# A change to a kernel

A Trainium2 kernel in Tile. Each change is traced through the code before it is run; then its result is given, and at the end why.

## The inputs

From the reference program:

~~~python
D_MODEL = 1024
BATCH = 1
SEQ = 256
DEPTH = 1
N_MIXERS = 4
NORM_EPS = 1e-6
GLA_HEADS = 4
GLA_DK = D_MODEL // 2
GLA_DV = D_MODEL
GLA_RANK = 16
GLA_TAU = 16.0
GLA_CHUNK = 64
GLA_IN = 2 * GLA_DK + 2 * GLA_DV + GLA_RANK
RWKV_HEAD = 64
RWKV_HEADS = D_MODEL // RWKV_HEAD
RWKV_DECAY_RANK = 64
RWKV_A_RANK = 64
RWKV_GATE_RANK = 128
RWKV_GN_EPS = 64e-5
RWKV_SHIFT_MIXES = 6
SB_HEADS = 16
SB_HEAD_DIM = D_MODEL // SB_HEADS
SB_BLOCK = 128
ML_HEADS = 4
ML_DK = D_MODEL // 2
ML_DV = D_MODEL
ML_CHUNK = 64
ML_IN = 2 * ML_DK + 2 * ML_DV + 2 * ML_HEADS
FFN_DIM = 2816
CONV_WIDTH = 3
ATT_HEADS = 8
ATT_HEAD_DIM = 128
KV_LATENT = 256
IDX_HEADS = 8
IDX_DIM = 64
TOPK_MAX = 256
Q_BLOCK = 128
ATT_SCALE = ATT_HEAD_DIM ** -0.5
INDEX_SCALE = (IDX_HEADS ** -0.5) * (IDX_DIM ** -0.5)
DN_HEADS = 8
DN_DK = 128
DN_DV = 128
CONV_WIDTH_2 = 4
CHUNK = 64
N_GROUPS = 4
EXPERTS_PER_GROUP = 8
N_EXPERTS = N_GROUPS * EXPERTS_PER_GROUP
EXPERT_TOPK = 2
EXPERT_FF = 512
MOE_BLOCK = 128
def setup_inputs(seed=0):
    out = dict(first_inputs(seed))
    for name, value in second_inputs(seed + 1).items():
        if name != "x":
            out[name + "_2"] = value
    return out
def setup_inputs(seed=0):
    import zlib
    import numpy as np
    out = dict(_drawn_inputs(seed))
    spreads = {}
    factors = {'l0_gla_out_norm': 2.958,
     'l0_norm2': 2.858,
     'l0_ffn_conv_b': 2.822,
     'b_ada_2': 3.515,
     'kv_norm_g_2': 7.494,
     'dn_norm_g_2': 31.643}
    for name, (base, spread) in spreads.items():
        noise = np.random.default_rng([zlib.crc32(name.encode()), seed]).standard_normal(out[name].shape)
        drawn = base * np.exp(spread * noise) if base else spread * noise
        out[name] = jnp.asarray(drawn.astype(out[name].dtype))
    for name, factor in factors.items():
        out[name] = (out[name] * factor).astype(out[name].dtype)
    return out
~~~

## The kernel

This version passes the check below. Parts that the changes do not touch are left out, as marked.

~~~python
import itertools
from contextlib import ExitStack
import numpy as np
import concourse.bass as bass
import concourse.tile as tile
from concourse import mybir
F32 = mybir.dt.float32
F32R = mybir.dt.float32r
I32 = mybir.dt.int32
AF = mybir.ActivationFunctionType
ALU = mybir.AluOpType
AX = mybir.AxisListType.X
PSUM = bass.MemoryType.PSUM
DRAM = bass.MemoryType.DRAM
T, D = 256, 1024
FF = 2816
NE = 32
CAP = 64
NRAW, NHI, NLO = 6, 4, 4
N_WO, N_UP, DN_ADA = 5, 4, range(18)
BIG = 1e30
ALPHA = float(2.0 ** 0.25)
ATT_SCALE = 128.0 ** -0.5
IDX_SCALE = (8.0 ** -0.5) * (64.0 ** -0.5)
C_COLS = {}
# ... lines 26 to 28 left out
    same = (s // 64) == (t // 64)
# ... lines 30 to 44 left out
    for tb in range(2):
# ... lines 46 to 56 left out
CONST = constants()
N_KEEP = C_COLS["u16"][0]
V_SIZES = [("gcw", 66), ("ucw", 66), ("gcb", 22), ("ucb", 22), ("cvw", 96), ("c", 8), ("bada", 48), ("fn", 8), ("lg", 8),
           ("lb", 8)]
V_COLS = {}
# ... lines 62 to 65 left out
V_N = _o
R_NAMES = ["norm1", "out_norm", "norm2", "ln_g1", "ln_b1"]
R_N = len(R_NAMES) * 1024
S_SIZES = [("kvg", 256), ("dng", 128), ("alog", 8), ("dtb", 8)]
S_COLS = {}
# ... lines 71 to 74 left out
S_N = _o
def build(tc, I, out, dbg=None):
    nc = tc.nc
    with ExitStack() as ctx:
        _build(ctx, tc, nc, I, out, dbg or {})
def _build(ctx, tc, nc, I, out, dbg):
    pe, act, dve, pool = nc.tensor, nc.scalar, nc.vector, nc.gpsimd
    keep = ctx.enter_context(tc.tile_pool(name="keep", bufs=1))
    wp = ctx.enter_context(tc.tile_pool(name="wp", bufs=3))
    resp = ctx.enter_context(tc.tile_pool(name="resp", bufs=2))
    xsp = ctx.enter_context(tc.tile_pool(name="xsp", bufs=1))
    smp = ctx.enter_context(tc.tile_pool(name="smp", bufs=4))
    pm = ctx.enter_context(tc.tile_pool(name="pm", bufs=4, space=PSUM))
    ps = ctx.enter_context(tc.tile_pool(name="ps", bufs=4, space=PSUM))
    dp = ctx.enter_context(tc.tile_pool(name="dp", bufs=1, space=DRAM))
    def tap(name, ap):
        if name in dbg:
            nc.sync.dma_start(out=dbg[name], in_=ap)
    def bank(pool_=None, name="bank"):
        p = ps if pool_ is None else pool_
        return p.tile([128, 512], F32, tag="b", name=name)
    xres = resp.tile([128, 2, 1024], F32, tag="res", name="xres")
    cst = keep.tile([128, N_KEEP], F32, name="cst")
    rstk = ExitStack()
    rp = rstk.enter_context(tc.tile_pool(name="early", bufs=1, side="right", reuse_waits="tile"))
    cst2 = rp.tile([128, CONST.shape[1] - N_KEEP], F32, name="cst2")
    junks = ExitStack()
    junkp = junks.enter_context(tc.tile_pool(name="junkp", bufs=2, side="right", reuse_waits="tile"))
    adas = ExitStack()
    adap = adas.enter_context(tc.tile_pool(name="ada", bufs=1))
    gla = ExitStack()
    gp = gla.enter_context(tc.tile_pool(reuse_waits="tile", name="gla", bufs=1))
    def g4(shape, name):
        return gp.tile([128] + list(shape), F32, tag="g4", name=name, bufs=8)
# ... lines 109 to 115 left out
    mhalf = keep.tile([128, 32], F32, name="mhalf")
    pool.memset(mhalf, -0.5)
    vec = rp.tile([128, V_N], F32, name="vec")
    svec = rp.tile([128, S_N], F32, name="svec")
    def C(n):
        o, s = C_COLS[n]
        return cst[:, o:o + s] if o < N_KEEP else cst2[:, o - N_KEEP:o - N_KEEP + s]
    def V(n):
        o, s = V_COLS[n]
        return vec[:, o:o + s]
    def SV(n):
        o, s = S_COLS[n]
        return svec[:, o:o + s]
    ident = C("ident")
    def row(n, pl, eng=None, **kw):
        r = pl.tile([128, 1024], F32, name="row_" + n, **kw)
        i = R_NAMES.index(n)
        (eng or pool).dma_start(out=r, in_=I["rows"][i * 1024:(i + 1) * 1024].partition_broadcast(128))
        return r
    lo_last, hi_last, raw_last = [None], [None], [None]
    pins = []
    def wload(src, kn, cn):
        raw = wp.tile([128, kn, cn], F32, tag="raw", name="raw", bufs=NRAW)
        raw_last[0] = nc.sync.dma_start(out=raw, in_=src).ins
        lo = wp.tile([128, kn, cn], F32R, tag="lo", name="wlo", bufs=NLO)
        hi = wp.tile([128, kn, cn], F32R, tag="hi", name="whi", bufs=NHI)
        with ExitStack() as st:
            if pins:
                for i in pins.pop(0):
                    st.enter_context(tc.issue_after(i))
            hi_last[0] = act.activation(out=hi, in_=raw, func=AF.Copy).ins
            lo_last[0] = dve.tensor_tensor(out=lo, in0=raw, in1=hi.bitcast(F32), op=ALU.subtract).ins
        return hi, lo
    def kslice(w, k0, kn, c0, cn):
        return w[k0 * 128:(k0 + kn) * 128, c0:c0 + cn].rearrange("(k p) n -> p k n", p=128)
    mm_last = [None]
    def mm3(o, ah, al, bh, bl, start, stop, **kw):
        pe.matmul(o, lhsT=ah, rhs=bh, start=start, stop=False, **kw)
        pe.matmul(o, lhsT=ah, rhs=bl, start=False, stop=False, **kw)
        mm_last[0] = pe.matmul(o, lhsT=al, rhs=bh, start=False, stop=stop, **kw).ins
    def linB_(xs, w, c0, ncols, sink):
        xh, xl = xs
        for ct in range(-(-ncols // 256)):
# ... lines 159 to 169 left out
    def linA_(xs, w, K, c0, sink, head=1, tail=1, fine=1):
        xh, xl = xs
        KT = K // 128
        for ct in range(2):
            p = [bank(pm) for _ in range(2)]
            def part(tb, k0, kn, hi, lo, cs=slice(0, 512)):
                ts = slice(tb * 128, (tb + 1) * 128)
                for k in range(kn):
                    kk = k0 + k
                    mm3(p[tb][:, cs], xh[:, kk, ts], xl[:, kk, ts], hi[:, k, cs], lo[:, k, cs], kk == 0, kk == KT - 1, skip_group_check=fine > 1)
# ... lines 180 to 199 left out
    def turns(*gens):
        gens = list(gens)
        while gens:
            for g in list(gens):
                try:
                    next(g)
                    yield
                except StopIteration:
                    gens.remove(g)
    def run(*gens):
        for _ in turns(*gens):
            pass
    def linA(*a, **k):
        run(linA_(*a, **k))
    def linB(*a, **k):
        run(linB_(*a, **k))
    def xtile(slot, dt=F32, name="xt", shape=(8, 256)):
        return xsp.tile([128] + list(shape), dt, tag=f"x{slot}", name=name)
    def split_pair(h, l):
        return xtile(h, F32R, "xh"), xtile(l, F32R, "xl")
    def tsplit_block(src, tb, xs, scale=1.0, kqs=(0, 1)):
# ... lines 221 to 234 left out
    def rsqrt(ms, eps, n):
        a = smp.tile([128, n], F32, tag="rs_a", name="rs_a")
        r = smp.tile([128, n], F32, tag="rs_r", name="rs_r")
        dve.tensor_scalar(out=a, in0=ms, scalar1=eps, scalar2=None, op0=ALU.add)
        pool.tensor_tensor(out=r, in0=a, in1=mhalf[:, :n], op=ALU.pow)
        return r
    def junk():
        return junkp.tile([128, 516], F32, tag="junk", name="junk")
    def rms_stat(src, n, scale):
        if n <= 512:
            ms = smp.tile([128, 1], F32, tag="ms", name="ms")
            act.activation(out=junk()[:, :n], in_=src, func=AF.Square, scale=scale, accum_out=ms)
            return rsqrt(ms, 1e-6, 1)
        m2 = smp.tile([128, 2], F32, tag="ms2", name="ms2")
        for i in range(2):
            half_stat(m2, i, src[:, i * 512:(i + 1) * 512])
        return half_rms(m2)
    def half_stat(m2, i, src):
        act.activation(out=junk()[:, :512], in_=src, func=AF.Square, scale=1 / 32.0, accum_out=m2[:, i:i + 1])
    def half_rms(m2):
        a = smp.tile([128, 1], F32, tag="rs_a1", name="rs_a1")
        r = smp.tile([128, 1], F32, tag="rs_r1", name="rs_r1")
        dve.scalar_tensor_tensor(out=a, in0=m2[:, 0:1], scalar=1e-6, in1=m2[:, 1:2], op0=ALU.add, op1=ALU.add)
        pow_last[0] = pool.tensor_tensor(out=r, in0=a, in1=mhalf[:, :1], op=ALU.pow).ins
        return r
    xs1 = split_pair(0, 1)
    def norm_split(src, g, tmp, tb, xs, r):
        for c in range(2):
            cs = slice(c * 512, (c + 1) * 512)
            dve.scalar_tensor_tensor(out=tmp[:, cs], in0=src[:, cs], scalar=r, in1=g[c], op0=ALU.mult, op1=ALU.mult)
        return tsplit_block(tmp, tb, xs)
    n1h = n1[:, 0:512], n1[:, 512:1024]
    va = gp.tile([128, 2, 1024], F32, name="va")
    def sink_v(ct, tb, p):
        act.activation(out=va[:, tb, ct * 512:(ct + 1) * 512], in_=p, func=AF.Copy)
    gv = linA_(xs1, I["l0_gla_w_in"], 1024, 1024, sink_v, head=2)
    r1 = rms_stat(xres[:, 0], 1024, 1 / 32.0), rms_stat(xres[:, 1], 1024, 1 / 32.0)
    for tb in range(2):
# ... lines 273 to 279 left out
    condT = adap.tile([128, 8], F32, name="condT")
    ada_acc = {}
    modT = adap.tile([128, 6, 8], F32, name="modT")
    def ada(m, kk):
        raw = wp.tile([128, 1024], F32, tag="raw", name="raw_a", bufs=NRAW)
        nc.sync.dma_start(out=raw, in_=I["w_ada_2"][0][kk * 128:(kk + 1) * 128, m * 1024:(m + 1) * 1024])
        if kk == 0:
            ada_acc[m] = adap.tile([128, 1024], F32, tag="ada", name="ada_acc")
        acc = ada_acc[m]
        with tc.issue_after(lo_last[0]):
            cs = condT[:, kk:kk + 1]
            if kk == 0:
                dve.tensor_scalar(out=acc, in0=raw, scalar1=cs, scalar2=None, op0=ALU.mult)
            else:
                dve.scalar_tensor_tensor(out=acc, in0=raw, scalar=cs, in1=acc, op0=ALU.mult, op1=ALU.add)
        if kk == 7:
# ... lines 296 to 310 left out
    def adas_():
        while ada_todo:
            ada(*ada_todo.pop(0))
            yield
    ada_gen = adas_()
    def ada_with(g):
        for _ in g:
            next(ada_gen, None)
            yield
    rowscr = dp.tile([9, 1024], F32, name="rowscr")
    ro = adap.tile([128, 9, 8], F32, name="ro")
    gbt = keep.tile([128, 2, 8], F32, name="gbt")
    sh1_, sc1_, gt1_, sh2_, sc2_, gt2_ = (modT[:, m] for m in range(6))
    def rows_out(n0, n):
        p = bank()
        pe.transpose(p[0:n * 8, 0:128], ro[:, n0:n0 + n].rearrange("p n j -> p (n j)"), ident)
        oT = adap.tile([n * 8, 128], F32, name=f"oT{n0}")
        dve.tensor_copy(out=oT, in_=p[0:n * 8, 0:128])
        pool.dma_start(out=rowscr[n0:n0 + n].rearrange("n (j c) -> (n j) c", j=8), in_=oT)
    def rows_a():
        dve.scalar_tensor_tensor(out=ro[:, 0], in0=sc1_, scalar=1.0, in1=V("fn"), op0=ALU.add, op1=ALU.mult)
        dve.tensor_scalar(out=ro[:, 1], in0=V("fn"), scalar1=ALPHA, scalar2=None, op0=ALU.mult)
        dve.tensor_copy(out=ro[:, 2], in_=sh1_)
        rows_out(0, 3)
    def rows_b():
        dve.tensor_scalar(out=ro[:, 3], in0=gt1_, scalar1=1.0, scalar2=None, op0=ALU.add)
        dve.tensor_scalar(out=ro[:, 4], in0=gt2_, scalar1=1.0, scalar2=None, op0=ALU.add)
        dve.scalar_tensor_tensor(out=ro[:, 5], in0=sc2_, scalar=1.0, in1=V("lg"), op0=ALU.add, op1=ALU.mult)
        dve.scalar_tensor_tensor(out=ro[:, 6], in0=sc2_, scalar=1.0, in1=V("lb"), op0=ALU.add, op1=ALU.mult)
        dve.tensor_tensor(out=ro[:, 6], in0=ro[:, 6], in1=sh2_, op=ALU.add)
        dve.tensor_scalar(out=ro[:, 7], in0=V("lg"), scalar1=ALPHA, scalar2=None, op0=ALU.mult)
        dve.tensor_scalar(out=ro[:, 8], in0=V("lb"), scalar1=ALPHA, scalar2=None, op0=ALU.mult)
        dve.tensor_copy(out=gbt, in_=ro[:, 5:7])
        rows_out(3, 6)
    def spread(src, n, ct, p=None):
        more, p = p is not None, bank() if p is None else p
        for j in range(4):
            r = n * 8 + ct * 4 + j
            pe.matmul(p[:, j * 128:(j + 1) * 128], lhsT=ident[0:src.shape[0], r:r + 1].to_broadcast([src.shape[0], 128]), rhs=src,
                      start=not more, stop=not more, skip_group_check=more)
        return p
    def spread_to(out, src, n):
        for ct in range(2):
            act.activation(out=out[:, ct * 512:(ct + 1) * 512], in_=spread(src, n, ct), func=AF.Copy)
        return out
    def scrow(src, name, pl, **kw):
        r = pl.tile([128, 1024], F32, name=name, **kw)
        pool.dma_start(out=r, in_=src.partition_broadcast(128))
        return r
    with gla:
        w = I["l0_gla_w_in"]
        wup = gp.tile([17, 512], F32, name="wup")
# ... lines 363 to 365 left out
        al = gp.tile([32, 256], F32, name="al")
# ... lines 367 to 369 left out
        def sink_q(ct, p):
            act.activation(out=qT[:, ct * 2:ct * 2 + 2], in_=p, func=AF.Copy, scale=128.0 ** -0.5)
        def sink_k(ct, p):
            hs = slice(ct * 2, ct * 2 + 2)
            act.activation(out=kT[:, hs], in_=p, func=AF.Copy)
            for t in (en, ed):
                dve.tensor_tensor(out=t[:, hs], in0=t[:, hs], in1=kT[:, hs], op=ALU.mult)
        def sink_r(ct, tb, p):
            s = slice(ct * 512, (ct + 1) * 512)
            g = gp.tile([128, 512], F32, tag="gr", name="gr", bufs=2)
            act.activation(out=g, in_=p, func=AF.Silu)
            dve.tensor_tensor(out=og[tb][:, s], in0=og[tb][:, s], in1=g, op=ALU.mult)
            if ct == 0:
                tsplit_block(og[tb], tb, xs2, kqs=(0,))
# ... lines 384 to 390 left out
        for tb in range(2):
# ... lines 392 to 395 left out
        for tb in range(2):
# ... lines 397 to 425 left out
        after = mm_last[0]
        scT = g4([2, 4, 128], "scT")
        ket = g4([2, 4, 128], "ket")
        for tb in range(2):
# ... lines 430 to 442 left out
        S = [None] * 4
        msq = [smp.tile([128, 4], F32, tag="gms", name="gms", bufs=2) for _ in range(2)]
        og = []
        for tb in range(2):
            og.append(g4([1024], "og"))
            for h in range(4):
                vs = slice(h * 256, (h + 1) * 256)
                o = bank()[:, 0:256]
                first = tb == 0
                pe.matmul(o, lhsT=scT[:, tb, h], rhs=va[:, tb, vs], start=True, stop=False, skip_group_check=True)
                for half in range(2):
                    n = tb * 2 + half
# ... lines 455 to 458 left out
                    if n < 3:
                        sp = bank()[:, 0:256]
                        pe.matmul(sp, lhsT=ket[rs, tb, h], rhs=va[rs, tb, vs], start=True, stop=True)
                        sn = gp.tile([128, 256], F32, tag=f"S{h}", name=f"S{h}", bufs=2)
# ... lines 463 to 471 left out
        for tb in range(2):
            tsplit_block(og[tb], tb, xs2, kqs=(1,))
    x1 = resp.tile([128, 2, 1024], F32, tag="res", name="x1")
    def sink_res(xin, xout, m2, more=None):
        def f(ct, tb, p):
            s = slice(ct * 512, (ct + 1) * 512)
            dve.tensor_tensor(out=xout[:, tb, s], in0=p, in1=xin[:, tb, s], op=ALU.add)
            half_stat(m2[tb], ct, xout[:, tb, s])
            if more:
                more(tb, s)
        return f
    def ms2s():
        return [smp.tile([128, 2], F32, tag="ms2", name="ms2") for _ in range(2)]
# ... lines 485 to 489 left out
    scr = [[dp.tile([8 * 16512], F32, name=f"scr{i}{hg}") for hg in range(2)] for i in range(2)]
    xs3 = split_pair(0, 1)
    hst = ExitStack()
    hp_ = hst.enter_context(tc.tile_pool(reuse_waits="tile", name="hrow", bufs=1))
    with tc.tile_pool(reuse_waits="tile", name="ffn", bufs=2) as fp:
# ... lines 495 to 497 left out
        for tb in range(2):
            ia, iv = norm_split(x1[:, tb], n2h, fp.tile([128, 1024], F32, tag="xn", name="xn2"), tb, xs3, r2[tb])
# ... lines 500 to 506 left out
        hh = fp.tile([128, 22, 256], F32R, name="hh", bufs=1)
        hl = fp.tile([128, 22, 256], F32R, name="hl", bufs=1)
# ... lines 509 to 514 left out
        def conv(p, c, ch, cw, cb, o):
            wv = V(cw).rearrange("p (j c) -> p j c", j=3)
            act.activation(out=o, in_=p[:, c], func=AF.Identity, scale=wv[:, 2, ch:ch + 1], bias=V(cb)[:, ch:ch + 1])
            dve.scalar_tensor_tensor(out=o[:, 1:], in0=p[:, c, :255], scalar=wv[:, 1, ch:ch + 1], in1=o[:, 1:],
                                     op0=ALU.mult, op1=ALU.add)
            dve.scalar_tensor_tensor(out=o[:, 2:], in0=p[:, c, :254], scalar=wv[:, 0, ch:ch + 1], in1=o[:, 2:],
                                     op0=ALU.mult, op1=ALU.add)
        for i in range(11):
            gu = {}
            def sink(nm, cw, cb):
                def f(ct, p):
                    o = fp.tile([128, 2, 256], F32, tag=nm, name=nm)
                    for c in range(2):
                        conv(p, c, i * 2 + c, cw, cb, o[:, c])
                    gu[nm] = o
                return f
# ... lines 531 to 539 left out
        xp = resp.tile([128, 2, 1024], F32, tag="res", name="xp")
        h1 = [fp.tile([128, 1024], F32, tag="xn", name=f"h1{i}") for i in range(2)]
        m2xp = ms2s()
        def scaled(tb, s):
            dve.tensor_tensor(out=h1[tb][:, s], in0=xp[:, tb, s], in1=sc1[:, s], op=ALU.mult)
# ... lines 545 to 558 left out
        for tb in range(2):
# ... lines 560 to 567 left out
    def sink_z(ct, tb, p):
        zv = ytok[tb].rearrange("p (h t) -> p h t", h=8)[:, ct * 4:ct * 4 + 4]
        act.activation(out=zv, in_=h4(p), func=AF.Silu)
        pool.tensor_tensor(out=zv, in0=zv, in1=SV("dng")[:, None, :].to_broadcast([128, 4, 128]), op=ALU.mult)
# ... lines 572 to 576 left out
        for tb in range(2):
# ... lines 578 to 582 left out
    dst = dstk.enter_context(tc.tile_pool(reuse_waits="tile", name="second", bufs=1))
    dnk = ExitStack()
    dnp = dnk.enter_context(tc.tile_pool(reuse_waits="tile", name="dn", bufs=1))
    sbc = ExitStack()
    sb = sbc.enter_context(tc.tile_pool(reuse_waits="tile", name="idx", bufs=1))
    def q4(shape=(128, 4, 256), name="q4", bufs=1):
        return sb.tile(list(shape), F32, tag=name, name=name, bufs=bufs)
    cqk = [dst.tile([128, 8, 256], F32, tag="cq", name="cqk0")]
    ytok = [dnp.tile([128, 1024], F32, name=f"ytok{i}") for i in range(2)]
    bc4 = lambda ap: ap[:, :, None].to_broadcast([128, 4, 128])
    mg = resp.tile([128, 2, 1024], F32, tag="res", name="mg")
    g1_ = dst.tile([128, 2, 1024], F32, name="g1_")
    def sink_g(t):
        def f(ct, tb, p):
            act.activation(out=t[:, tb, ct * 512:(ct + 1) * 512], in_=p, func=AF.Tanh, scale=0.5)
        return f
    def sink_b(t, fin):
        def f(ct, tb, p):
            g = t[:, tb, ct * 512:(ct + 1) * 512]
            dve.scalar_tensor_tensor(out=g, in0=g, scalar=1.0, in1=p, op0=ALU.add, op1=ALU.mult)
            if fin:
                dve.tensor_tensor(out=g, in0=g, in1=g1_[:, tb, ct * 512:(ct + 1) * 512], op=ALU.add)
        return f
    kidx = sb.tile([128, 256], F32, name="kidx")
    smT = sb.tile([128, 256], F32, name="smT")
    def sink_sm(ct, p):
        act.activation(out=kidx[0:64], in_=p[0:64, 0], func=AF.Copy)
        act.activation(out=smT[64:96], in_=p[64:96, 0], func=AF.Copy)
    linB(xsh, I["wsm"], 0, 128, sink_sm)
    pool.dma_start(out=kidx[64:128], in_=kidx[0:64])
    smt = sb.tile([128, 2, 24], F32, name="smt")
    p = bank()
    for tb in range(2):
# ... lines 616 to 622 left out
        for tb in range(2):
# ... lines 624 to 627 left out
    for tb in range(2):
        r = rms_stat(pv[:, tb], 256, 1 / 16.0)
        dve.scalar_tensor_tensor(out=kv[:, tb], in0=pv[:, tb], scalar=r, in1=SV("kvg"), op0=ALU.mult, op1=ALU.mult)
    kvh = dst.tile([128, 2, 256], F32R, name="kvh")
    kvl = dst.tile([128, 2, 256], F32R, name="kvl")
# ... lines 633 to 635 left out
        for tb in range(2):
# ... lines 637 to 641 left out
    wi = sb.tile([128, 2, 8], F32, name="wi")
    dve.tensor_scalar(out=wi, in0=smt[:, :, 0:8], scalar1=IDX_SCALE, scalar2=None, op0=ALU.mult)
    mb = []
    for tb in range(2):
        Sk = 128 * (tb + 1)
        acc = sb.tile([128, 256], F32, tag="iacc", name="iacc", bufs=2)
        for h in range(8):
# ... lines 649 to 651 left out
            rl = sb.tile([128, 256], F32, tag="rl", name="rl", bufs=3)
# ... lines 653 to 659 left out
        v0 = sb.tile([128, 256], F32, tag="tkv", name="tkv", bufs=2)
        v1 = sb.tile([128, 256], F32, tag="tkv", name="tkw", bufs=2)
# ... lines 662 to 665 left out
        for it in range(8):
            m8 = sb.tile([128, 8], F32, tag="m8", name="m8", bufs=2)
            dve.max(out=m8, in_=v0[:, :Sk])
            dve.match_replace(out=v0[:, :Sk], in_to_replace=m8, in_values=v0[:, :Sk], imm_value=-3e38)
        m = dst.tile([128, 256], F32, tag="mb", name="mb", bufs=2)
# ... lines 671 to 673 left out
    cqk.append(xtile(0, name="cqk1"))
    cvs = xtile(1, name="cvs")
    def dn_conv(hg, *others):
        cv = {"q": cqk[hg][:, 0:4], "k": cqk[hg][:, 4:8], "v": cvs[:, hg * 4:hg * 4 + 4]}
        ssq = smp.tile([128, 2, 2, 4], F32, tag="ssq", name="ssq", bufs=2)
# ... lines 679 to 705 left out
        def allc():
            for g in convs:
                yield from g
        return cv, ssq, turns(allc(), *others)
    def s16(name, n=8):
        return dst.tile([128, 2, n], F32, name=name)
    b8 = lambda ap: ap[:, None, :].to_broadcast([128, 2, 8])
    av, bv = smt[:, :, 8:16], smt[:, :, 16:24]
    za = sb.tile([128, 2, 8], F32, name="za")
    zb = sb.tile([128, 2, 8], F32, name="zb")
# ... lines 716 to 721 left out
    ea = sb.tile([128, 8], F32, name="ea")
# ... lines 723 to 725 left out
    be = s16("be")
# ... lines 727 to 729 left out
    GG = s16("GG", 16)
    p = bank()
    pv = p[:, 0:32].rearrange("p (t c) -> p t c", t=2)
    for tb in range(2):
# ... lines 734 to 736 left out
    G, GL = GG[:, :, 0:8], GG[:, :, 8:16]
# ... lines 738 to 742 left out
    wr = sb.tile([128, 8, 36], F32, name="wr")
    pool.dma_start(out=wr, in_=I["wr"].rearrange("(k p) n -> p k n", p=128))
    wgb = [keep.tile([128, 8, 36], F32, name="wg"), sb.tile([128, 8, 36], F32, name="wb")]
    wgs = sb.tile([128, 2, 36], F32, name="wgs")
    wst = keep.tile([128, 2, 36], F32, name="wst")
# ... lines 748 to 757 left out
    sb = sbc.enter_context(tc.tile_pool(reuse_waits="tile", name="dnb", bufs=1))
    def dtile(shape, name, bufs=1):
        return sb.tile([128] + list(shape), F32, tag=name, name=name, bufs=bufs)
    def turned(src):
        p = bank()
        for h in range(4):
            pe.transpose(h4(p)[:, h], src[:, h:h + 1].to_broadcast([128, 128]), ident)
        return p
    def dn_prep_a(hg, cv, ssq):
# ... lines 767 to 769 left out
        rqk = smp.tile([128, 2, 2, 4], F32, tag="rqk", name="rqk", bufs=2)
# ... lines 771 to 775 left out
        bk = smp.tile([128, 2, 4], F32, tag="bk", name="bk", bufs=2)
        kg = smp.tile([128, 2, 4], F32, tag="kg", name="kg", bufs=2)
        kt_ = smp.tile([128, 2, 4], F32, tag="kt", name="kt", bufs=2)
# ... lines 779 to 781 left out
        AT = dtile((2, 4, 128), "AT")
        qkT = dst.tile([128, 2, 4, 128], F32, tag="qkT", name="qkT", bufs=2)
        gl = smp.tile([128, 2, 4, 2], F32, tag="gl", name="gl", bufs=2)
        for tb in range(2):
# ... lines 786 to 815 left out
        W = dtile((512,), "am", 2)[0:64, 0:256].rearrange("p (a b) -> p a b", a=16)
# ... lines 817 to 825 left out
    def dn_prep_b(hg, d, others, n):
# ... lines 827 to 829 left out
        TT = dtile((2, 4, 128), "TT")
# ... lines 831 to 833 left out
        for tb in range(2):
# ... lines 835 to 847 left out
        for tb in range(2):
# ... lines 849 to 853 left out
        for l in (4, 5):
# ... lines 855 to 859 left out
            for tb in range(2):
                am = dtile((4, 128), "am", 2)
                pool.tensor_tensor(out=am, in0=AT[:, tb], in1=C(f"m{l}")[:, None, :].to_broadcast([128, 4, 128]), op=ALU.mult)
                X = dtile((4, 128), "X", 2)
# ... lines 864 to 869 left out
            for tb in range(2):
                X = Xs[tb]
# ... lines 872 to 880 left out
        for tb in range(2):
# ... lines 882 to 886 left out
    def dn_chunks(hg, d):
# ... lines 888 to 890 left out
        for n in range(4):
# ... lines 892 to 902 left out
            if n < 3:
# ... lines 904 to 907 left out
                if n == 0:
                    dve.tensor_copy(out=Sn, in_=pSv)
                else:
                    dve.tensor_tensor(out=Sn, in0=St, in1=bc4(gl[:, tb, :, half]), op=ALU.mult)
                    dve.tensor_tensor(out=Sn, in0=Sn, in1=pSv, op=ALU.add)
            def inter(start):
                for h in range(4):
                    pe.matmul(pov[rs, h], lhsT=qd[:, h, n * 64:(n + 1) * 64], rhs=St[:, h], start=start and h == 0, stop=False, skip_group_check=True)
            if tb == 1:
                inter(True)
            if half == 1:
                for h in range(4):
                    pe.matmul(pov[:, h], lhsT=qkT[:, tb, h], rhs=vn[:, h], start=tb == 0 and h == 0, stop=tb == 1, skip_group_check=True)
                if tb == 0:
                    inter(False)
            if n < 3:
                St = Sn
            if half == 1:
# ... lines 926 to 929 left out
                ms = smp.tile([128, 4], F32, tag="ms4", name="ms4", bufs=2)
                dve.tensor_reduce(out=ms, in_=jv, op=ALU.add, axis=AX)
                dve.tensor_scalar(out=ms, in0=ms, scalar1=1 / 128.0, scalar2=1e-6, op0=ALU.mult, op1=ALU.add)
                rr = smp.tile([128, 4], F32, tag="rr4", name="rr4", bufs=2)
# ... lines 934 to 943 left out
    qa = dst.tile([128, 8, 256], F32, tag="cq", name="qa")
    def sink_qa(ct, p):
        act.activation(out=qa[:, ct * 2:ct * 2 + 2], in_=p, func=AF.Copy)
    kth, vat = [], []
    def kv_():
        wuk, wuv = (I[n][0].rearrange("h (k p) d -> p (h k) d", p=128) for n in ("w_uk_2", "w_uv_2"))
        for hp in range(4):
            if hp % 2 == 0:
                hi, lo = wload(wuk[:, hp * 4:hp * 4 + 8], 8, 128)
                kth.append(dst.tile([128, 4, 256], F32, tag="qkT", name="kth", bufs=2))
# ... lines 954 to 964 left out
        for ct in range(2):
# ... lines 966 to 968 left out
            for tb in range(2):
# ... lines 970 to 975 left out
                yield
    def more():
        yield from linA_(xsh, w, 1024, 7000, sink_g(g1_))
        yield from linB_(xsh, w, 0, 1024, sink_qa)
        yield from kv_()
    g1 = more()
    dn_prep_b(1, d1, g1, NB1)
    dn_chunks(1, d1)
    run(g1)
    ydn = split_pair(3, 0)
    for tb in range(2):
# ... lines 987 to 992 left out
    pre = ctx.enter_context(tc.tile_pool(reuse_waits="tile", name="pre", bufs=1, side="right"))
    rowsT = pre.tile([48, 128], F32, name="rowsT")
    pool.dma_start(out=rowsT, in_=rowscr[3:9].rearrange("n (j c) -> (n j) c", j=8))
    sbc = ExitStack()
    sb = sbc.enter_context(tc.tile_pool(reuse_waits="tile", name="att", bufs=1))
    plist = []
    ahead = []
    for pr in range(NE // 2):
        for nm in ("w_gate_2", "w_up_2"):
            for kk in range(4):
                plist.append((pr, nm, kk, I[nm][0, 2 * pr:2 * pr + 2, kk * 256:(kk + 1) * 256, :].rearrange("e (p k) n -> p e (k n)", k=2)))
        for q in ([pr - 1] if pr and pr != MID + 1 else []) + ([pr] if pr in (MID, NE // 2 - 1) else []):
            for kk in range(4):
                plist.append((q, "w_down_2", kk, I["w_down_2"][0].rearrange("e r n -> (e r) n")[2 * q * 512:(2 * q + 2) * 512, kk * 256:(kk + 1) * 256].rearrange("(q p) n -> p q n", p=128)))
        ahead.append(len(plist))
    plist.insert(FIRST, plist.pop(EP))
    ahead[0] = max(ahead[0], FIRST + 1)
    lohi = [(wp, t, NLO) for i in range(NLO) for t in ("lo", "hi")]
    ring = [("pf", "half", 1)] + [(wp, "raw", NRAW)] * RA + lohi[:RB] + [(wp, "raw", NRAW)] * (NRAW - RA) + lohi[RB:]
    pf, pe_, res_ = ("pf", "pf", NPF), (pre, "pe", NPE), (resp, "res", 2)
    x_ = [(xsp, f"x{i}", 1) for i in range(4)]
    big = [(k - 100, t) for k, t in enumerate([pe_] * NPE + [x_[3], x_[0]] + [pf] * (NPF - 1))] + [(k - 50, t) for k, t in enumerate([x_[1], x_[2], pf, res_])]
    half = [(k - 80, t) for k, t in enumerate(ring)]
    cyc = []
    for i in range(len(plist)):
        if i == FIRST:
            cyc.append((("pf", "early", 2),) * 2)
            continue
        big.sort(key=lambda t: t[0])
        if big[0][0] <= half[1][0]:
            cyc.append(big.pop(0)[1])
            big.append((i, cyc[-1]))
        else:
            cyc.append((half.pop(0)[1], half.pop(0)[1]))
            half += [(i, t) for t in cyc[-1]]
    ends = sorted(range(4), key=lambda n: max(i for i, t in enumerate(cyc) if t == x_[n]))
    wt = {}
    cnt = [0]
    piece_last = [None]
    def load(d, s):
        with tc.issue_after(piece_last[0]) if piece_last[0] else ExitStack():
            piece_last[0] = nc.sync.dma_start(out=d, in_=s).ins
    def wpiece(n=1):
        for _ in range(n):
            if cnt[0] == len(plist):
                return
            pr, nm, kk, src = plist[cnt[0]]
            slot = cyc[cnt[0]]
            cnt[0] += 1
            fm = "p (q n) -> p q n"
            if len(slot) == 2:
                for e, (pl, tg, bf) in enumerate(slot):
                    pl = mp if pl == "pf" else pl
                    t = pl.tile([128, 1024], F32, tag=tg, name="wmoe", bufs=bf)
                    d, s = (t, src[:, e]) if nm != "w_down_2" else (t.rearrange(fm, q=4), src[:, e * 4:e * 4 + 4])
                    load(d, s)
                    wt[pr, nm, kk, e] = t
            else:
                pl, tg, bf = slot
                pl = mp if pl == "pf" else pl
                t = pl.tile([128, 2, 1024], F32, tag=tg, name="wmoe", bufs=bf)
                if nm != "w_down_2":
                    load(t, src)
                elif cnt[0] < len(plist):
                    load(t.rearrange("p e (q n) -> p (e q) n", q=4), src)
                else:
                    for h in range(2):
                        for e in range(2):
                            load(t[:, e, h * 512:h * 512 + 512].rearrange("p (q n) -> p q n", q=2), src[:, e * 4 + 2 * h:e * 4 + 2 * h + 2])
                for e in range(2):
                    wt[pr, nm, kk, e] = t[:, e]
    yatt = xtile(1, F32R, "yatth"), sb.tile([128, 8, 256], F32R, name="yattl")
    def att_p(tb, hp):
# ... lines 1066 to 1075 left out
        mx = smp.tile([128, 2], F32, tag="mx", name="mx")
        dve.tensor_reduce(out=mx, in_=s, op=ALU.max, axis=AX)
        dve.tensor_scalar(out=mx, in0=mx, scalar1=-1.0, scalar2=None, op0=ALU.mult)
        sums = smp.tile([128, 2], F32, tag="sums", name="sums")
# ... lines 1080 to 1106 left out
    for st in steps:
        pend.append(st + (att_p(*st),))
        if len(pend) == AHD:
            att_y(*pend.pop(0))
    for t in pend:
        att_y(*t)
    tap("yatt_h", yatt[0].bitcast(F32))
    tap("yatt_l", yatt[1].bitcast(F32))
    for _ in linA_(ydn, I["w_br_dn_2"][0], 1024, 0, sink_b(g1_, False)):
        if cnt[0] < NPE:
            wpiece()
# ... lines 1118 to 1124 left out
    mp = ctx2.enter_context(tc.tile_pool(reuse_waits="tile", name="moe", bufs=2))
    xsm = split_pair(1, 2)
    for tb in range(2):
        tsplit_block(mg[:, tb], tb, xsm, scale=0.5)
    gt1 = spread_to(mp.tile([128, 1024], F32, name="gt1", tag="xg", bufs=1), rowsT, 0)
    gbi = mp.tile([128, 2, 4, 2], F32, name="gbi", bufs=1)
    for n in range(2):
        pool.dma_start(out=gbi[:, n], in_=rowscr[5 + n].rearrange("(q p k) -> p q k", q=4, k=2))
    def mt(shape, name):
        return mp.tile([128] + list(shape), F32, name=name, bufs=1)
    lst = [smp.tile([128, 4, 6], F32, tag="bnst", name="bnst") for _ in range(2)]
    v3 = resp.tile([128, 2, 1024], F32, tag="res", name="v3")
    v3T = mp.tile([128, 8, 256], F32, tag="pf", name="v3T", bufs=NPF)
    plg = [bank() for _ in range(2)]
    late = []
    def sink_o(c, tb, p):
# ... lines 1141 to 1149 left out
        for q in range(c, c + n, 256):
            dve.bn_stats(out=lst[tb][:, q // 256], in_=v3[:, tb, q:q + 256])
        def more():
            p = bank()
            pv = p.rearrange("p (k t) -> p k t", k=4)
            for i, k in enumerate(ks):
                pe.transpose(pv[:, i], v3[:, tb, k * 128:(k + 1) * 128], ident)
            act.activation(out=v3T[:, ks[0]:ks[-1] + 1, tb * 128:(tb + 1) * 128], in_=pv[:, 0:len(ks)], func=AF.Copy)
            yield 1
            for k in ks:
                pe.matmul(plg[tb][:, 0:36], lhsT=v3T[:, k, tb * 128:(tb + 1) * 128], rhs=wgb[0][:, k], start=k == 0, stop=k == 7)
# ... lines 1161 to 1168 left out
    def lstat(st):
        mvv = smp.tile([128, 2], F32, tag="bnmv", name="bnmv")
        dve.bn_aggr(out=mvv, in_=st)
        return mvv[:, 0:1], rsqrt(mvv[:, 1:2], 1e-5, 1)
# ... lines 1173 to 1181 left out
    def route(tb):
        m, r = lstat(lst[tb])
        nm = smp.tile([128, 1], F32, tag="nm", name="nm")
# ... lines 1185 to 1204 left out
        if tb:
            pe.matmul(p[:, 0:32], lhsT=C("ones"), rhs=sel[:, 0], start=True, stop=False)
        i = pe.matmul(p[:, 0:32], lhsT=C("lall"), rhs=sel[:, tb], start=tb == 0, stop=True)
        dve.scalar_tensor_tensor(out=pos[:, tb], in0=sel[:, tb], scalar=-1000.0, in1=p[:, 0:32], op0=ALU.mult, op1=ALU.add)
        return i.ins
    def onehots(pr, tb):
        return dve.tensor_tensor(out=dms[pr][:, tb], in0=pos[:, tb, 2 * pr:2 * pr + 2, None].to_broadcast([128, 2, 64]),
                                 in1=C("io64")[:, None, :].to_broadcast([128, 2, 64]), op=ALU.is_equal).ins
    def pick(p, pr, f4, tb):
        for f in range(4):
            ff = f4 * 4 + f
            pe.matmul(p[:, f * 128:(f + 1) * 128], lhsT=n3[:, tb, (ff // 2) * 256 + ff % 2:(ff // 2) * 256 + 256:2], rhs=dms[pr][:, tb].rearrange("p e c -> p (e c)"),
                      start=tb == 0 and f == 0, stop=tb == 1, skip_group_check=True)
    dms = {0: mp.tile([128, 2, 2, 64], F32, tag="dm", name="dm", bufs=1)}
    picked = [bank() for _ in range(2)]
# ... lines 1220 to 1247 left out
    def gather(pr):
        if pr:
            dms[pr] = mp.tile([128, 2, 2, 64], F32, tag="dm", name="dm", bufs=1)
            for tb in range(2):
                onehots(pr, tb)
        dm = dms[pr]
        xg = mp.tile([128, 8, 128], F32, tag="xg", name="xg", bufs=1)
        for f4 in range(2):
            p = picked[f4] if pr == 0 else bank()
            pv = p.rearrange("p (k t) -> p k t", k=4)
            for tb in range(2 if pr else 0):
                pick(p, pr, f4, tb)
            for f in range(4):
                ff = f4 * 4 + f
                act.activation(out=xg[:, ff], in_=pv[:, f], func=AF.Identity, scale=gbi[:, 0, ff // 2, ff % 2:ff % 2 + 1],
                               bias=gbi[:, 1, ff // 2, ff % 2:ff % 2 + 1])
        if pr == 0:
            with tc.issue_after(idm):
                gates()
        dg = dm
        for tb in range(2):
            dve.tensor_tensor(out=dg[:, tb], in0=dm[:, tb], in1=Gm[:, tb, 2 * pr:2 * pr + 2, None].to_broadcast([128, 2, 64]), op=ALU.mult)
        p = bank()
        pv = p[:, 0:256].rearrange("p (k t) -> p k t", k=2)
        for tb in range(2):
            pe.transpose(pv[:, tb], dg[:, tb].rearrange("p e c -> p (e c)"), ident)
        cT = mp.tile([128, 2, 128], F32, tag="cT", name="cT", bufs=3)
        act.activation(out=cT, in_=pv, func=AF.Copy)
        return xg, cT
    NP = NE // 2
    xg, cT = gather(0)
    gov = mt([2, 32], "gov")
    dve.tensor_scalar(out=gov, in0=pos, scalar1=CAP - 1000.0, scalar2=None, op0=ALU.is_ge)
# ... lines 1281 to 1285 left out
    novi = mp.tile([1, 1], I32, name="novi", bufs=1)
    dve.tensor_copy(out=novi, in_=p[0:1, 0:1])
    dve.tensor_tensor(out=gov, in0=gov, in1=Gm, op=ALU.mult)
    normT = mp.tile([16, 128], F32, name="normT", bufs=1)
    pool.dma_start(out=normT, in_=I["rows"][3072:5120].rearrange("(q c) -> q c", q=16))
    def overflow():
        def wdyn(nm, kk, rows, shape, e):
            t = mp.tile([128] + shape, F32, tag="xg", name="wdyn", bufs=1)
            pool.dma_start(out=t, in_=I[nm][0, bass.ds(e, 1), kk * rows:(kk + 1) * rows, :].rearrange("o (k p) n -> p (o k) n", p=128))
            return t
        nover = nc.values_load(novi[0:1, 0:1], min_val=0, max_val=1024)
        with tc.If(nover > 0):
            with tc.For_i(0, NE, 1) as e:
                for tb in range(2):
                    a = hst_[0][:, 0]
                    for nm in ("w_gate_2", "w_up_2"):
                        gu = bank()
                        for kk in range(4):
                            t = wdyn(nm, kk, 256, [2, 512], e)
                            for k in range(2):
# ... lines 1306 to 1308 left out
                                hk = mp.tile([128, 128], F32, tag="ye", name="hk")
                                act.activation(out=hk, in_=p[:, 0:128], func=AF.Identity, scale=gbt[:, 0, f:f + 1], bias=gbt[:, 1, f:f + 1])
                                pe.matmul(gu, lhsT=hk, rhs=t[:, k], start=f == 0, stop=f == 7)
                        if nm == "w_gate_2":
                            act.activation(out=a, in_=gu, func=AF.Silu)
                        else:
                            dve.tensor_tensor(out=a, in0=a, in1=gu, op=ALU.mult)
                    p = bank()
# ... lines 1317 to 1326 left out
                    for ct, cs in enumerate(halves):
                        a = hst_[0][:, 0]
                        dve.scalar_tensor_tensor(out=a, in0=py[ct], scalar=gov[:, tb, bass.ds(e, 1)], in1=gt2[:, cs], op0=ALU.mult, op1=ALU.mult)
                        pe.matmul(yps[tb][ct], lhsT=ident, rhs=a, start=False, stop=False, skip_group_check=True)
    fst = [smp.tile([128, 4, 6], F32, tag="bnst", name="bnst") for _ in range(2)]
    hst_ = []
    def early(name):
        return mp.tile([128, 1024], F32, tag="early", name=name, bufs=2)
    def gate_up(pr, xg):
        gps = {}
        for nm in ("w_gate_2", "w_up_2"):
            p = bank()
            for k in range(8):
                for e in range(2):
                    es = slice(e * 64, e * 64 + 64)
                    pe.matmul(p[es], lhsT=xg[:, k, es], rhs=wt[pr, nm, k // 2, e][:, (k % 2) * 512:(k % 2) * 512 + 512], start=k == 0, stop=k == 7)
            gps[nm] = p
        if pr == 0:
            hst_.append(early("hsT").rearrange("p (a n) -> p a n", a=2))
        hs_ = hst_[0][:, 0]
        act.activation(out=hs_, in_=gps["w_gate_2"], func=AF.Silu)
        dve.tensor_tensor(out=hs_, in0=hs_, in1=gps["w_up_2"], op=ALU.mult)
        return hs_
    def turn(hs_, last=False):
        p = bank()
        pv = p.rearrange("p (k t) -> p k t", k=4)
        for k in range(4):
            pe.transpose(pv[:, k], hs_[:, k * 128:(k + 1) * 128], ident)
        hT = mp.tile([128, 4, 128], F32, tag="xg", name="hT", bufs=1) if last else h4(hst_[0][:, 1])
        act.activation(out=hT, in_=pv, func=AF.Copy)
        return hT
    def down(pr, hT, cT):
        last = pr == NP - 1
        def combine(c, ye):
            for tb in range(2):
                yq = yps[tb][c // 2][:, c % 2 * 256:c % 2 * 256 + 256]
                pe.matmul(yq, lhsT=cT[:, tb], rhs=ye, start=pr == 0 and c % 2 == 0, stop=last, skip_group_check=True)
                if last:
                    dve.bn_stats(out=fst[tb][:, c], in_=yq)
        ye = None
        for c in range(4):
            yp = bank()
            for k in range(4):
                for e in range(2):
                    es = slice(e * 64, e * 64 + 64)
                    i = pe.matmul(yp[es, 0:256], lhsT=hT[:, k, es], rhs=wt[pr, "w_down_2", c, e][:, k * 256:(k + 1) * 256], start=k == 0, stop=k == 3)
            if ye is not None:
                with tc.issue_after(i.ins):
                    combine(c - 1, ye)
            ye = mp.tile([128, 256], F32, tag="ye", name="ye")
            dve.tensor_tensor(out=ye, in0=yp[:, 0:256], in1=gt2[:, c * 256:(c + 1) * 256], op=ALU.mult)
        combine(3, ye)
    todo = None
    for pr in range(NP):
        last = pr == NP - 1
        while cnt[0] < ahead[pr]:
            wpiece()
        if last:
# ... lines 1385 to 1387 left out
        hs_, cT_ = gate_up(pr, xg), cT
        if not last and pr != MID:
            xg, cT = gather(pr + 1)
        if pr == 1:
            yps = [[bank(pm) for _ in range(2)] for _ in range(2)]
            gt2 = spread_to(early("gt2"), rowsT, 1)
        if pr == RES:
            for ct in range(2):
                pa = spread(rowsT, 4, ct)
                for tb in range(2):
                    spread(rowsT, 5, ct, yps[tb][ct])
                    for q in range(0, 512, 256):
                        ax = mp.tile([128, 256], F32, tag="ye", name="ax")
                        dve.tensor_tensor(out=ax, in0=n3[:, tb, ct * 512 + q:ct * 512 + q + 256], in1=pa[:, q:q + 256], op=ALU.mult)
                        pe.matmul(yps[tb][ct][:, q:q + 256], lhsT=ident, rhs=ax, start=False, stop=False, skip_group_check=True)
        nxt = turn(hs_, True) if last else None
        if todo is not None:
            down(*todo)
        todo = pr, nxt if last else turn(hs_), cT_
        if pr == MID or last:
            down(*todo)
            todo = None
        if pr == MID:
            overflow()
            xg, cT = gather(pr + 1)
    mrs = [lstat(fst[tb]) for tb in range(2)]
    fin = xtile(ends[1], name="fin", shape=(2, 1024))
    for tb in range(2):
        v = fin[:, tb]
        for ct, cs in enumerate(halves):
            dve.scalar_tensor_tensor(out=v[:, cs], in0=yps[tb][ct], scalar=mrs[tb][0], in1=lgb[:, 0, cs], op0=ALU.subtract, op1=ALU.mult)
            dve.scalar_tensor_tensor(out=v[:, cs], in0=v[:, cs], scalar=mrs[tb][1], in1=lgb[:, 1, cs], op0=ALU.mult, op1=ALU.add)
            nc.sync.dma_start(out=out[0, tb * 128:(tb + 1) * 128, cs], in_=v[:, cs])
NPE, NPF, MID, N1 = 6, 3, 7, 18
GR = 2
RES = 4
FIRST, EP = 10, 3
RA, RB = 5, 2
TA, TB = 1, 2
BA, AHD = (0, 2), 3
# ... lines 1428 to 1430 left out
    def fm(a, n):
        return a.reshape(-1, n, 128).transpose(2, 0, 1).reshape(128, -1)
# ... lines 1433 to 1451 left out
DIRECT = ["x", "l0_gla_w_in", "l0_gla_w_out", "l0_ffn_w_up", "l0_ffn_w_down", "w_ada_2", "w_in_2", "w_uk_2",
          "w_uv_2", "w_br_att_2", "w_br_dn_2", "w_out_2", "w_gate_2", "w_up_2", "w_down_2"]
def kernel(**inputs):
    import concourse.bacc as _bacc
    from concourse.bass_utils import run_bass_kernel_spmd as _run
    nc = _bacc.Bacc("TRN2", target_bir_lowering=False, num_devices=1)
    arrays, I = {}, {}
    for n, a in pack(inputs).items():
        arrays[f"in_{n}_dram"] = a
        I[n] = nc.dram_tensor(f"in_{n}_dram", a.shape, mybir.dt.from_np(a.dtype), kind="ExternalInput").ap()
    out = nc.dram_tensor("out_0_dram", (1, T, D), F32, kind="ExternalOutput").ap()
# ... lines 1463 to 1467 left out
~~~

## The check

Each version is built for the chip and then run in the instruction-level simulator with its race detector on. The run must end, and the outputs must be finite and agree with the reference within bounds. A version can fail by a data race, a semaphore race, a deadlock, NaN or inf, wrong values, a read of memory that it has not written, or a refusal by the build. The simulator fills memory that was never written with NaN and refuses most reads of bytes that still belong to an earlier tile. Tile gives a tile its slot at its first write; tiles of one tag take their slots in the order in which the code first writes them, while other ready work may be reordered; a deadlock over slots is found when the kernel is built.

## Change 1, to the kernel above

~~~diff
--- before.py
+++ after.py
@@ -347,7 +347,7 @@
         for j in range(4):
             r = n * 8 + ct * 4 + j
             pe.matmul(p[:, j * 128:(j + 1) * 128], lhsT=ident[0:src.shape[0], r:r + 1].to_broadcast([src.shape[0], 128]), rhs=src,
-                      start=not more, stop=not more, skip_group_check=more)
+                      start=not more or j == 0, stop=not more, skip_group_check=more)
         return p
     def spread_to(out, src, n):
         for ct in range(2):
@@ -1006,6 +1006,7 @@
                 plist.append((q, "w_down_2", kk, I["w_down_2"][0].rearrange("e r n -> (e r) n")[2 * q * 512:(2 * q + 2) * 512, kk * 256:(kk + 1) * 256].rearrange("(q p) n -> p q n", p=128)))
         ahead.append(len(plist))
     plist.insert(FIRST, plist.pop(EP))
+    plist.insert(FIRST, plist.pop(EP))
     ahead[0] = max(ahead[0], FIRST + 1)
     lohi = [(wp, t, NLO) for i in range(NLO) for t in ("lo", "hi")]
     ring = [("pf", "half", 1)] + [(wp, "raw", NRAW)] * RA + lohi[:RB] + [(wp, "raw", NRAW)] * (NRAW - RA) + lohi[RB:]
@@ -1015,8 +1016,10 @@
     half = [(k - 80, t) for k, t in enumerate(ring)]
     cyc = []
     for i in range(len(plist)):
-        if i == FIRST:
-            cyc.append((("pf", "early", 2),) * 2)
+        if i in (FIRST - 1, FIRST):
+            cyc.append((("pf", "early", 3), ("pf", "early", 3) if i == FIRST else half.pop(0)[1]))
+            if i < FIRST:
+                half.append((i, cyc[-1][1]))
             continue
         big.sort(key=lambda t: t[0])
         if big[0][0] <= half[1][0]:
@@ -1271,7 +1274,7 @@
         pv = p[:, 0:256].rearrange("p (k t) -> p k t", k=2)
         for tb in range(2):
             pe.transpose(pv[:, tb], dg[:, tb].rearrange("p e c -> p (e c)"), ident)
-        cT = mp.tile([128, 2, 128], F32, tag="cT", name="cT", bufs=3)
+        cT = few[0][:, 1 + pr % 3].rearrange("p (t c) -> p t c", t=2) if pr % 3 else mp.tile([128, 2, 128], F32, tag="cT", name="cT", bufs=1)
         act.activation(out=cT, in_=pv, func=AF.Copy)
         return xg, cT
     NP = NE // 2
@@ -1306,7 +1309,7 @@
                                 f = kk * 2 + k
                                 p = bank()
                                 pe.transpose(p[:, 0:128], n3[:, tb, f * 128:(f + 1) * 128], ident)
-                                hk = mp.tile([128, 128], F32, tag="ye", name="hk")
+                                hk = ye_tile()[:, 0:128]
                                 act.activation(out=hk, in_=p[:, 0:128], func=AF.Identity, scale=gbt[:, 0, f:f + 1], bias=gbt[:, 1, f:f + 1])
                                 pe.matmul(gu, lhsT=hk, rhs=t[:, k], start=f == 0, stop=f == 7)
                         if nm == "w_gate_2":
@@ -1331,7 +1334,11 @@
     fst = [smp.tile([128, 4, 6], F32, tag="bnst", name="bnst") for _ in range(2)]
     hst_ = []
     def early(name):
-        return mp.tile([128, 1024], F32, tag="early", name=name, bufs=2)
+        return mp.tile([128, 1024], F32, tag="early", name=name, bufs=3)
+    few, fewn = [], [0]
+    def ye_tile():
+        fewn[0] += 1
+        return few[0][:, fewn[0] % 2]
     def gate_up(pr, xg):
         gps = {}
         for nm in ("w_gate_2", "w_up_2"):
@@ -1343,6 +1350,7 @@
             gps[nm] = p
         if pr == 0:
             hst_.append(early("hsT").rearrange("p (a n) -> p a n", a=2))
+            few.append(early("few").rearrange("p (a n) -> p a n", a=4))
         hs_ = hst_[0][:, 0]
         act.activation(out=hs_, in_=gps["w_gate_2"], func=AF.Silu)
         dve.tensor_tensor(out=hs_, in0=hs_, in1=gps["w_up_2"], op=ALU.mult)
@@ -1360,7 +1368,7 @@
         def combine(c, ye):
             for tb in range(2):
                 yq = yps[tb][c // 2][:, c % 2 * 256:c % 2 * 256 + 256]
-                pe.matmul(yq, lhsT=cT[:, tb], rhs=ye, start=pr == 0 and c % 2 == 0, stop=last, skip_group_check=True)
+                pe.matmul(yq, lhsT=cT[:, tb], rhs=ye, start=False, stop=last, skip_group_check=True)
                 if last:
                     dve.bn_stats(out=fst[tb][:, c], in_=yq)
         ye = None
@@ -1373,7 +1381,7 @@
             if ye is not None:
                 with tc.issue_after(i.ins):
                     combine(c - 1, ye)
-            ye = mp.tile([128, 256], F32, tag="ye", name="ye")
+            ye = ye_tile()
             dve.tensor_tensor(out=ye, in0=yp[:, 0:256], in1=gt2[:, c * 256:(c + 1) * 256], op=ALU.mult)
         combine(3, ye)
     todo = None
@@ -1381,23 +1389,25 @@
         last = pr == NP - 1
         while cnt[0] < ahead[pr]:
             wpiece()
+        hs_, cT_ = gate_up(pr, xg), cT
         if last:
             lgb = xtile(ends[0], name="lgb", shape=(2, 1024))
             for n in range(2):
                 spread_to(lgb[:, n], normT, n)
-        hs_, cT_ = gate_up(pr, xg), cT
         if not last and pr != MID:
             xg, cT = gather(pr + 1)
         if pr == 1:
             yps = [[bank(pm) for _ in range(2)] for _ in range(2)]
+            for ct in range(2):
+                for tb in range(2):
+                    spread(rowsT, 5, ct, yps[tb][ct])
             gt2 = spread_to(early("gt2"), rowsT, 1)
         if pr == RES:
             for ct in range(2):
                 pa = spread(rowsT, 4, ct)
                 for tb in range(2):
-                    spread(rowsT, 5, ct, yps[tb][ct])
                     for q in range(0, 512, 256):
-                        ax = mp.tile([128, 256], F32, tag="ye", name="ax")
+                        ax = ye_tile()
                         dve.tensor_tensor(out=ax, in0=n3[:, tb, ct * 512 + q:ct * 512 + q + 256], in1=pa[:, q:q + 256], op=ALU.mult)
                         pe.matmul(yps[tb][ct][:, q:q + 256], lhsT=ident, rhs=ax, start=False, stop=False, skip_group_check=True)
         nxt = turn(hs_, True) if last else None
@@ -1421,7 +1431,7 @@
 NPE, NPF, MID, N1 = 6, 3, 7, 18
 GR = 2
 RES = 4
-FIRST, EP = 10, 3
+FIRST, EP = 11, 2
 RA, RB = 5, 2
 TA, TB = 1, 2
 BA, AHD = (0, 2), 3
~~~

### Trace

1. Hunks in order.
- `spread`: `start` becomes true at `j == 0` also when a bank is passed in; touches `yps` banks.
- Second `plist.insert(FIRST, plist.pop(EP))`: reorders weight pieces.
- `cyc`: indices `FIRST - 1` and `FIRST` use tag "early" (bufs 3); one slot comes from `half`.
- `cT`: columns of `few` for `pr % 3 != 0`, else tag "cT" with bufs 1.
- `hk` becomes `ye_tile()[:, 0:128]`.
- `early` bufs 3; new `few`, `fewn`, `ye_tile`.
- `gate_up`: `few` allocated at `pr == 0` as [128, 4, 256].
- `combine`: `start=False` always.
- `ye = ye_tile()`.
- `gate_up` moves ahead of the `lgb` block.
- `spread(rowsT, 5, ...)` into `yps` moves from `pr == RES` to `pr == 1`.
- `ax = ye_tile()`.
- `FIRST, EP = 11, 2`.

2. PSUM seeding at `pr == 1`. For each `yps[tb][ct]`, `j = 0` has `start=True`, columns 0:128, 128 output partitions. The Trainium skill, "PSUM — Partial Sum Buffer", states that such a matmul clears the written-bits of the whole bank on the quadrants written, and that a later matmul without the flag overwrites where the bit is clear. So `j = 1..3` overwrite columns 128:512 and set their bits. Each `yps` is its own [128, 512] fp32 bank, so no other group loses bits. Does a `combine` come earlier? At `pr = 0`, `todo` is None, so `down(0)` first runs in `pr = 1`, after the seeding lines. All later `combine` and `ax` matmuls add. The sum has the same terms as before. `skip_group_check=more` stays true on these matmuls.

3. Layout of `few`. Slices 0..3 are 256 columns each. `ye_tile` returns `few[0][:, fewn[0] % 2]`, so slices 1, 0, 1, 0. `cT` uses `1 + pr % 3` with `pr % 3` in {1, 2}: slices 2 and 3. No overlap. `gather(0)` runs before `few` is defined, but `0 % 3` is false, so the conditional takes the `mp.tile` branch and never evaluates `few[0]`. `gather(1)` follows `gate_up(0)`, which has appended to `few`.

4. Lifetime of `cT`. In trip `pr`: `gather(pr + 1)` writes, then `down(pr - 1)` reads `cT(pr - 1)`, and `cT(pr)` is pending. Three consecutive residues are live: trip 1 holds 0 (tag), 1 (slice 2), 2 (slice 3). Trip 3: `gather(4)` rewrites slice 2, whose last reader `down(1)` ran in trip 2. Trip 2: `gather(3)` needs the single "cT" slot, released by `down(0)` in trip 1. Trip 7: no gather first; `down(6)`, `down(7)`, then `gather(8)` into slice 3, last read by `down(5)`. Trip 14: `gather(15)` takes the tag slot after `down(12)` in trip 13. No live value is overwritten.

5. `ye` alternation. In `down`, trip `c` runs `combine(c - 1, ye)` before `ye = ye_tile()`; the slice taken was last read by `combine(c - 2)`. Every `ye` is consumed by `combine(3, ye)` inside the same call, and `ax` and `hk` are read by the matmul on the next line. Each is written before read under the name `few`; Tile orders these accesses from the tile's access history. In `overflow`, eight calls per weight name are traced, and nothing in slices 0 and 1 is live across `down(7)`. Slice 3 is rewritten after the `If`. Lines 1306 to 1326 are partly left out.

6. Piece order. Original indices: 0–3 gate0 k0..3, 4–7 up0, 8–11 gate1, 12–15 up1, 16–19 down0. First pop(2) removes gate0 k2 and inserts it at 11; second pop(2) removes gate0 k3 and inserts it at 11. Result: 0 g0k0, 1 g0k1, 2–5 up0, 6–9 gate1, 10 g0k2, 11 g0k3, 12.. up1. `ahead[0] = max(8, 12) = 12`, so both are traced before `gate_up(0)`. Lines 1161 to 1247 may call `wpiece` earlier; they are partly left out.

7. Slots in `cyc`. Indices 0–5 take `pe_` (keys -100..-95), 6 `x3`, 7 `x0`, 8 and 9 `pf` (keys -92, -91). Index 10 takes ("pf","early",3) for e = 0 and `half.pop(0)[1]` = ("pf","half",1) for e = 1; index 11 takes two early slots. Both entries have length 2, so `wpiece` unpacks them. Tag "early" thus holds A = g0k2 e0, B = g0k3 e0, C = g0k3 e1: three of three.

8. Can the early tag deadlock? A, B, C are read only by the gate0 matmuls (k = 4, 5 for A; 6, 7 for B, C). After those, `hsT` (first write: the Silu of `gps["w_gate_2"]`), `few` (first write: `cT` copy in `gather(1)`) and `gt2` (trip 1) take the three slots, in the order written. These three live to the end and no fourth tile follows. The gate0 matmuls need pieces 0, 1, 10, 11 and `xg(0)`, none waiting on `hsT`. Pieces 6–9 load ahead of 10 on the chained queue, on the same slots as before; they do not wait on gate0.

9. Shifted `half` ring. After index 10 the ring is raw×5, lo, hi, raw, lo, hi, lo, hi, lo, hi, then "half" with key 10: 15 entries. Index 12: best big key -50 against -78, so raw, raw. 13: raw, raw. 14: raw, lo. 15: hi, raw. 16: lo, hi. 17: lo, hi. 18: lo, hi (`half[1]` key -66). 19: `half[1]` key 12, so `x1`; 20 `x2`, 21 `pf`, 22 `res`. In the earlier version index 11 took two ring slots and 12–17 took twelve, leaving one, so `x1` came at 18; now it comes one later. From 23: `pe_` pieces 0–5 are reused, then by oldest key. Piece 23 is traced in trip 2, after `gate_up(0)` freed piece 0. The pool of slots is unchanged apart from one extra half-piece on "early", so each reuse distance is equal or longer. Per-tag counts in the ring equal `bufs` (6 raw, 4 lo, 4 hi, 1 half) and both lists are used oldest first, matching first-write order. The longest need: down(pr-1) pieces traced in trip `pr` wait for slots read in trips up to `pr - 1`, with about 21 pieces of capacity against 12 per trip. No cycle appears.

10. Moved `lgb`. `ends` is computed from the new `cyc`. `lgb` takes the x slot whose last piece is earliest; after `gate_up(15)` more pieces have been read than before it. If that slot held a down14 or down15 piece, the spread copy would wait on later matmuls; the last 16 pieces fall on about 21 slots, four of them x slots spaced among the big ones, so the earliest-ending one most likely holds a trip-14 or gate/up piece. The full sequence was not run by hand.

11. Space per partition in `moe`: early +4096 B, "cT" 3×1024 → 1024 (-2048 B), "ye" 2×1024 removed unless used in left-out lines (-2048 B). Net zero. `hk` as `lhsT` is a [128, 128] fp32 SBUF slice, legal for TensorE.

12. Weighing. No certain fault was found. Remaining risks: a slot cycle at the tail (step 10), or slice use of `few` within the `If` loop. The riskiest new access is `combine` with `start=False`, closed by `start=not more or j == 0` at `pr == 1`. The version is expected to pass.

Verdict before the run: it passes the check (chance of passing: 76 in 100).

### Result

The version passed the check.

## Why change 1 passed

A near version deadlocked:

~~~text
DeadlockException: Deadlock detected!
Tile lgb_10098 (needed by I-10104, InstActivation from kernel.py::354) is waiting for a slot of tag 'x3' of pool 'xsp' (bufs=1); all of that tag's slots are held by wmoe_10049.
Tile bank_10123 (needed by I-10124, InstMatmult from kernel.py::1349) is waiting for a slot of tag 'b' of pool 'ps' (bufs=4); all of that tag's slots are held by bank_10099, bank_10105, bank_10111, bank_10117.
If the tiles on a line above must be live at the same time, raise bufs= for their tag or give some of them another tag.
  line 1473, in kernel: with tile.TileContext(nc) as tc:
~~~

From that version to this one:

~~~diff
--- before.py
+++ after.py
@@ -1390,9 +1390,9 @@
         while cnt[0] < ahead[pr]:
             wpiece()
+        hs_, cT_ = gate_up(pr, xg), cT
         if last:
             lgb = xtile(ends[0], name="lgb", shape=(2, 1024))
             for n in range(2):
                 spread_to(lgb[:, n], normT, n)
-        hs_, cT_ = gate_up(pr, xg), cT
         if not last and pr != MID:
             xg, cT = gather(pr + 1)
~~~

The change holds because `gate_up(pr, xg)` now stands ahead of the `lgb` block.

Running `cyc` by hand with `FIRST = 11`, `x3` gets pieces 6, 29, then every 21st up to 176. `x0` ends at 177, `x1` at 187 and `x2` at 188, so `ends[0]` is 3. With `ahead[14]` = 176, piece 176 is the first `w_gate_2` piece of pair 15, read only in `gate_up(15)`.

In the near version the `lgb` block came first. Two `spread_to` calls of two banks each took all four slots of tag 'b' in `ps` (bank_10099, bank_10105, bank_10111, bank_10117). Their copies into lgb_10098 waited for 'x3', held by wmoe_10049, by the recount piece 176, the last `wmoe` tile of that tag. Its reader needed bank_10123, and no slot was free.

The rule comes from the code and the message: tiles of one tag are first written in code order, and a slot frees only after its tile's last access. The build found the cycle, so no program resulted.

The original kernel had the same order as the near version. With `FIRST = 10`, `x3` ended at piece 175, a `w_down_2` piece that `down(13)` reads in trip 14, so the slot was free in time (by hand, not run).

The other risk, `start=False` in `combine`, is closed by `start=not more or j == 0`, under the Trainium skill's "PSUM — Partial Sum Buffer".

On a chip. No chip run of this version is shown, and a pass in the simulator leaves that open.

The trace in hindsight. Steps 2 to 8 closed the PSUM, `few` and "early" risks correctly. The deciding place, step 10, rested on a guess ("most likely holds a trip-14 or gate/up piece"). The recount gives `x3`, piece 176, a gate piece of pair 15. The trace missed that this makes the move of `gate_up` necessary, and step 12 ranked `combine` as the riskiest access.

Step 9 is false in "each reuse distance is equal or longer": the first raw entry went from 22 (11 to 33) to 21 (12 to 33), without harm.

Step 5 counts eight `ye_tile` calls per weight name in `overflow`; that holds for each `tb`, so sixteen are traced, without harm. Steps 5, 6 and 11 leaned partly on left-out lines. The pass settles the first doubt of step 12, the slot cycle at the tail. For the slices of `few` inside the `If`, it shows that the build accepts them; that body runs only when `nover > 0`, and nothing shown says whether it ran.

To carry over. When a change shifts a computed rotation of tiles over shared tags, run the rotation to its last index and find which tile last holds the slot that a later tile reuses. Check that the holder's reader is written before code that fills every PSUM slot while waiting for that slot.
